# Timing of the sum-of-squares passes at the end of the first FFN, and the scheduling anchor that the output-projection weight splits leave for the memory preparation

A Trainium2 kernel in Tile, reviewed for correctness before it was run.

## The reference

~~~python
import math
import jax, jax.numpy as jnp
from jax import lax
import numpy as np
D_MODEL = 1024
BATCH = 1
SEQ = 512
DEPTH = 1
MEM_LEN = 256
EPS = 1e-6
SSD_HEADS = 16
SSD_HEAD_DIM = 64
SSD_WIDTH = SSD_HEADS * SSD_HEAD_DIM
SSD_GROUPS = 4
SSD_STATE = 128
CONV_WIDTH = 4
SSD_CHUNK = 128
CONV_CH = SSD_WIDTH + 2 * SSD_GROUPS * SSD_STATE
DA_HEADS = 8
DA_HEAD_DIM = 64
DA_V_DIM = 2 * DA_HEAD_DIM
DA_WIDTH = DA_HEADS * DA_V_DIM
Q_BLOCK = 128
NUM_BUCKETS = 32
MAX_DISTANCE = 128
IN_SIZES = (SSD_WIDTH, CONV_CH, SSD_HEADS, DA_WIDTH, DA_WIDTH, DA_WIDTH)
IN_WIDTH = SSD_WIDTH + CONV_CH + SSD_HEADS + 3 * DA_WIDTH
MIX_WIDTH = SSD_WIDTH + DA_WIDTH
CROSS_HEADS = 4
CROSS_HEAD_DIM = D_MODEL // CROSS_HEADS
D_FF = 2816
kernel_name = 'hymba_ssd_diffattn_macaron_layer'
def rms_norm(x, w):
    x32 = x.astype(jnp.float32)
    y = x32 * lax.rsqrt(jnp.mean(x32 * x32, axis=-1, keepdims=True) + EPS)
    return y.astype(x.dtype) * w
def swiglu(h, w_in, w_out):
    gate, up = jnp.split(h @ w_in, 2, axis=-1)
    return (jax.nn.silu(gate) * up) @ w_out
def split_sizes(u, sizes):
    idx, acc = [], 0
    for s in sizes[:-1]:
        acc += s
        idx.append(acc)
    return jnp.split(u, idx, axis=-1)
def causal_dwconv(u, w, b):
    y = lax.conv_general_dilated(u, w[:, None, :], window_strides=(1,),
                                 padding=[(CONV_WIDTH - 1, 0)],
                                 dimension_numbers=('NWC', 'WIO', 'NWC'),
                                 feature_group_count=u.shape[-1])
    return y + b
def ssd_scan(xh, dt, a, b_in, c_in):
    bsz, seqlen, nh, hp = xh.shape
    ng, ns = b_in.shape[2], b_in.shape[3]
    r = nh // ng
    nc = seqlen // SSD_CHUNK
    xdt = (xh * dt[..., None]).reshape(bsz, nc, SSD_CHUNK, ng, r, hp)
    la = (dt * a).reshape(bsz, nc, SSD_CHUNK, ng, r)
    bc = b_in.reshape(bsz, nc, SSD_CHUNK, ng, ns)
    cc = c_in.reshape(bsz, nc, SSD_CHUNK, ng, ns)
    la_cum = jnp.cumsum(la, axis=2)
    causal = jnp.tril(jnp.ones((SSD_CHUNK, SSD_CHUNK), dtype=bool))
    seg = la_cum[:, :, :, None] - la_cum[:, :, None, :]
    decay = jnp.exp(jnp.where(causal[None, None, :, :, None, None], seg, -jnp.inf))
    cb = jnp.einsum('bclgn,bcsgn->bclsg', cc, bc)
    y_diag = jnp.einsum('bclsg,bclsgr,bcsgrp->bclgrp', cb, decay, xdt)
    decay_to_end = jnp.exp(la_cum[:, :, -1:] - la_cum)
    chunk_states = jnp.einsum('bclgn,bclgr,bclgrp->bcgrpn', bc, decay_to_end, xdt)
    chunk_decay = jnp.exp(la_cum[:, :, -1])
    def step(state, inp):
        st, dec = inp
        return state * dec[..., None, None] + st, state
    init = jnp.zeros_like(chunk_states[:, 0])
    _, prev = lax.scan(step, init, (jnp.moveaxis(chunk_states, 1, 0),
                                    jnp.moveaxis(chunk_decay, 1, 0)))
    prev = jnp.moveaxis(prev, 0, 1)
    y_off = jnp.einsum('bclgn,bcgrpn,bclgr->bclgrp', cc, prev, jnp.exp(la_cum))
    return (y_diag + y_off).reshape(bsz, seqlen, nh, hp)
def rel_bucket(rel):
    n = jnp.maximum(-rel, 0)
    max_exact = NUM_BUCKETS // 2
    nf = jnp.maximum(n, 1).astype(jnp.float32)
    large = max_exact + (jnp.log(nf / max_exact) / math.log(MAX_DISTANCE / max_exact)
                         * (NUM_BUCKETS - max_exact)).astype(jnp.int32)
    large = jnp.minimum(large, NUM_BUCKETS - 1)
    return jnp.where(n < max_exact, n, large)
def diff_attention(q, k, v, lam, rel_bias):
    bsz, seqlen, nh, _, dh = q.shape
    nb = seqlen // Q_BLOCK
    scale = dh ** -0.5
    qb = jnp.moveaxis(q.reshape(bsz, nb, Q_BLOCK, nh, 2, dh), 1, 0)
    k_pos = jnp.arange(seqlen)
    def block(args):
        q_blk, i = args
        q_pos = i * Q_BLOCK + jnp.arange(Q_BLOCK)
        rel = k_pos[None, :] - q_pos[:, None]
        bias = jnp.transpose(rel_bias[rel_bucket(rel)], (2, 0, 1)).astype(jnp.float32)
        logits = jnp.einsum('bqhcd,bkhcd->bhcqk', q_blk, k,
                            preferred_element_type=jnp.float32) * scale
        logits = logits + bias[None, :, None]
        logits = jnp.where(rel[None, None, None] <= 0, logits, -jnp.inf)
        p = jax.nn.softmax(logits, axis=-1)
        w = p[:, :, 0] - lam * p[:, :, 1]
        return jnp.einsum('bhqk,bkhe->bqhe', w.astype(v.dtype), v,
                          preferred_element_type=jnp.float32)
    out = lax.map(block, (qb, jnp.arange(nb)))
    return jnp.moveaxis(out, 0, 1).reshape(bsz, seqlen, nh, 2 * dh)
def hybrid_mixer(h, w_in, conv_w, conv_b, dt_bias, a_log, d_skip, ssd_norm_w,
                 lq1, lk1, lq2, lk2, subln_w, rel_bias, w_out, lambda_init):
    bsz, seqlen, _ = h.shape
    z, xbc, dt_raw, q, k, v = split_sizes(h @ w_in, IN_SIZES)
    xbc = jax.nn.silu(causal_dwconv(xbc, conv_w, conv_b))
    xs, bs, cs = jnp.split(xbc, [SSD_WIDTH, SSD_WIDTH + SSD_GROUPS * SSD_STATE], axis=-1)
    dt = jax.nn.softplus(dt_raw.astype(jnp.float32) + dt_bias.astype(jnp.float32))
    a = -jnp.exp(a_log.astype(jnp.float32))
    xh = xs.reshape(bsz, seqlen, SSD_HEADS, SSD_HEAD_DIM).astype(jnp.float32)
    y = ssd_scan(xh, dt, a,
                 bs.reshape(bsz, seqlen, SSD_GROUPS, SSD_STATE).astype(jnp.float32),
                 cs.reshape(bsz, seqlen, SSD_GROUPS, SSD_STATE).astype(jnp.float32))
    y = y + d_skip.astype(jnp.float32)[:, None] * xh
    y = y.reshape(bsz, seqlen, SSD_WIDTH) * jax.nn.silu(z.astype(jnp.float32))
    yg = y.reshape(bsz, seqlen, SSD_GROUPS, SSD_WIDTH // SSD_GROUPS)
    yg = yg * lax.rsqrt(jnp.mean(yg * yg, axis=-1, keepdims=True) + EPS)
    y_ssd = yg.reshape(bsz, seqlen, SSD_WIDTH).astype(h.dtype) * ssd_norm_w
    q = q.reshape(bsz, seqlen, DA_HEADS, 2, DA_HEAD_DIM)
    k = k.reshape(bsz, seqlen, DA_HEADS, 2, DA_HEAD_DIM)
    v = v.reshape(bsz, seqlen, DA_HEADS, DA_V_DIM)
    lam = (jnp.exp(jnp.sum(lq1.astype(jnp.float32) * lk1.astype(jnp.float32)))
           - jnp.exp(jnp.sum(lq2.astype(jnp.float32) * lk2.astype(jnp.float32)))
           + lambda_init)
    o = diff_attention(q, k, v, lam, rel_bias)
    o = o * lax.rsqrt(jnp.mean(o * o, axis=-1, keepdims=True) + EPS)
    y_attn = (o.astype(h.dtype) * subln_w * (1.0 - lambda_init)).reshape(bsz, seqlen, DA_WIDTH)
    return jnp.concatenate([y_ssd, y_attn], axis=-1) @ w_out
def memory_cross_attention(h, mem_n, w_cq, w_ck, w_cv, w_co):
    bsz, seqlen, _ = h.shape
    mlen = mem_n.shape[1]
    q = (h @ w_cq).reshape(bsz, seqlen, CROSS_HEADS, CROSS_HEAD_DIM)
    k = (mem_n @ w_ck).reshape(bsz, mlen, CROSS_HEADS, CROSS_HEAD_DIM)
    v = (mem_n @ w_cv).reshape(bsz, mlen, CROSS_HEADS, CROSS_HEAD_DIM)
    logits = jnp.einsum('bqhd,bkhd->bhqk', q, k,
                        preferred_element_type=jnp.float32) * (CROSS_HEAD_DIM ** -0.5)
    p = jax.nn.softmax(logits, axis=-1)
    o = jnp.einsum('bhqk,bkhd->bqhd', p.astype(v.dtype), v).reshape(bsz, seqlen, D_MODEL)
    return o @ w_co
def setup_inputs(seed: int = 0) -> dict:
    key = jax.random.key(seed)
    ks = jax.random.split(key, 32)
    f32 = jnp.float32
    def nrm(k, shape, scale):
        return jax.random.normal(k, shape, f32) * scale
    def gain(k, shape):
        return 1.0 + 0.02 * jax.random.normal(k, shape, f32)
    L = DEPTH
    dt0 = jnp.exp(jax.random.uniform(ks[10], (L, SSD_HEADS), f32,
                                     math.log(1e-3), math.log(1e-1)))
    dt_bias = dt0 + jnp.log(-jnp.expm1(-dt0))
    a_log = jnp.log(jax.random.uniform(ks[11], (L, SSD_HEADS), f32, 1.0, 16.0))
    return {
        'x': jax.random.normal(ks[0], (BATCH, SEQ, D_MODEL), f32),
        'mem': jax.random.normal(ks[1], (BATCH, MEM_LEN, D_MODEL), f32),
        'norm_ffn1_w': gain(ks[2], (L, D_MODEL)),
        'ffn1_w_in': nrm(ks[3], (L, D_MODEL, 2 * D_FF), D_MODEL ** -0.5),
        'ffn1_w_out': nrm(ks[4], (L, D_FF, D_MODEL), D_FF ** -0.5),
        'norm_mix_w': gain(ks[5], (L, D_MODEL)),
        'w_in_mix': nrm(ks[6], (L, D_MODEL, IN_WIDTH), D_MODEL ** -0.5),
        'conv_w': nrm(ks[7], (L, CONV_WIDTH, CONV_CH), CONV_WIDTH ** -0.5),
        'conv_b': nrm(ks[8], (L, CONV_CH), 0.01),
        'dt_bias': dt_bias,
        'a_log': a_log,
        'd_skip': gain(ks[9], (L, SSD_HEADS)),
        'ssd_norm_w': gain(ks[12], (L, SSD_WIDTH)),
        'lambda_q1': nrm(ks[13], (L, DA_HEAD_DIM), 0.1),
        'lambda_k1': nrm(ks[14], (L, DA_HEAD_DIM), 0.1),
        'lambda_q2': nrm(ks[15], (L, DA_HEAD_DIM), 0.1),
        'lambda_k2': nrm(ks[16], (L, DA_HEAD_DIM), 0.1),
        'subln_w': gain(ks[17], (L, DA_V_DIM)),
        'rel_bias': nrm(ks[18], (NUM_BUCKETS, DA_HEADS), 0.2),
        'w_out_mix': nrm(ks[19], (L, MIX_WIDTH, D_MODEL), MIX_WIDTH ** -0.5),
        'norm_cross_w': gain(ks[20], (L, D_MODEL)),
        'norm_mem_w': gain(ks[21], (L, D_MODEL)),
        'w_cq': nrm(ks[22], (L, D_MODEL, D_MODEL), D_MODEL ** -0.5),
        'w_ck': nrm(ks[23], (L, D_MODEL, D_MODEL), D_MODEL ** -0.5),
        'w_cv': nrm(ks[24], (L, D_MODEL, D_MODEL), D_MODEL ** -0.5),
        'w_co': nrm(ks[25], (L, D_MODEL, D_MODEL), D_MODEL ** -0.5),
        'norm_ffn2_w': gain(ks[26], (L, D_MODEL)),
        'ffn2_w_in': nrm(ks[27], (L, D_MODEL, 2 * D_FF), D_MODEL ** -0.5),
        'ffn2_w_out': nrm(ks[28], (L, D_FF, D_MODEL), D_FF ** -0.5),
        'norm_final_w': gain(ks[29], (D_MODEL,)),
    }
def reference(x, mem, norm_ffn1_w, ffn1_w_in, ffn1_w_out, norm_mix_w, w_in_mix,
              conv_w, conv_b, dt_bias, a_log, d_skip, ssd_norm_w,
              lambda_q1, lambda_k1, lambda_q2, lambda_k2, subln_w, rel_bias,
              w_out_mix, norm_cross_w, norm_mem_w, w_cq, w_ck, w_cv, w_co,
              norm_ffn2_w, ffn2_w_in, ffn2_w_out, norm_final_w):
    for l in range(DEPTH):
        lambda_init = 0.8 - 0.6 * math.exp(-0.3 * l)
        x = x + 0.5 * swiglu(rms_norm(x, norm_ffn1_w[l]), ffn1_w_in[l], ffn1_w_out[l])
        x = x + hybrid_mixer(rms_norm(x, norm_mix_w[l]), w_in_mix[l], conv_w[l], conv_b[l],
                             dt_bias[l], a_log[l], d_skip[l], ssd_norm_w[l],
                             lambda_q1[l], lambda_k1[l], lambda_q2[l], lambda_k2[l],
                             subln_w[l], rel_bias, w_out_mix[l], lambda_init)
        x = x + memory_cross_attention(rms_norm(x, norm_cross_w[l]),
                                       rms_norm(mem, norm_mem_w[l]),
                                       w_cq[l], w_ck[l], w_cv[l], w_co[l])
        x = x + 0.5 * swiglu(rms_norm(x, norm_ffn2_w[l]), ffn2_w_in[l], ffn2_w_out[l])
    return rms_norm(x, norm_final_w)
_drawn_inputs = setup_inputs
def setup_inputs(seed=0):
    import zlib
    import numpy as np
    out = dict(_drawn_inputs(seed))
    spreads = {}
    factors = {'norm_ffn1_w': 5.14,
     'conv_b': 7.741,
     'd_skip': 7.157,
     'ssd_norm_w': 5.409,
     'lambda_k1': 3.642,
     'lambda_k2': 3.28,
     'subln_w': 6.868,
     'norm_cross_w': 8.0,
     'norm_mem_w': 8.0,
     'norm_ffn2_w': 8.0,
     'norm_final_w': 2.928}
    for name, (base, spread) in spreads.items():
        noise = np.random.default_rng([zlib.crc32(name.encode()), seed]).standard_normal(out[name].shape)
        drawn = base * np.exp(spread * noise) if base else spread * noise
        out[name] = __import__('jax').numpy.asarray(drawn.astype(out[name].dtype))
    for name, factor in factors.items():
        out[name] = (out[name] * factor).astype(out[name].dtype)
    return out
~~~

## The kernel before

This version passed the check below.

Parts that the change does not touch are left out, as marked.

~~~python
from contextlib import ExitStack, contextmanager
from itertools import chain, islice
import math
import numpy as np
import concourse.bass as bass
import concourse.tile as tile
from concourse import mybir
from concourse.masks import make_identity, make_upper_triangular
F32 = mybir.dt.float32
R32 = mybir.dt.float32r
AF = mybir.ActivationFunctionType
ALU = mybir.AluOpType
AX = mybir.AxisListType
P = 128
T = 512
D = 1024
KT = D // P
NF = 22
MEM = 256
EPS = 1e-6
NPLAIN = 6
THIRDS = ((0, 8), (8, 8), (16, 6))
THIRDS2 = ((0, 6), (6, 8), (14, 8))
NUM_BUCKETS = 32
MAX_DISTANCE = 128
RW = 640
NSLOT = 55
NHALF = 16
LEAD = 4
W = {"h0": 3.4, "hs": 3.3, "hv": 2.08, "hp": 6.75}
W |= {"g0": 8.28, "gc": 0.75, "gx": 0.92, "gb": 2.59, "gs": 0.51, "gt": 2.0, "gd": 6.9, "gy": 0.38, "gq": 11.02, "gn": 6.52}
W |= {"c0": 4.97, "cs": 3.0, "ct": 4.82}
SPLIT, AHEAD = 5, 2
MASKED = 8e30
B11, B12, B21, B22 = range(4)
LAMBDA_INIT = 0.8 - 0.6 * math.exp(-0.3 * 0)
C_FFN1, C_MIX, C_CROSS, C_MEM, C_FFN2, C_SSD = (8 * i for i in range(6))
C_CONVB = 48
C_CONVW = 64
C_SUBLN = 128
C_DSKIP = 129
NPAR = 137
class Order:
# ... lines 44 to 47 left out
    def add(self, gen):
        self.dense.append(gen)
    def spawn(self, gen, after=0.0):
        self.chains.append([self.t + after, gen])
    def step(self, c):
# ... lines 53 to 56 left out
    def run(self):
        blocked = None
        while self.dense or self.chains:
            ready = [c for c in self.chains if c[0] <= self.t]
            if ready:
                self.step(ready[0])
                continue
            if blocked is not None and blocked():
                blocked = None
            if self.dense and blocked is None:
                try:
                    blocked = next(self.dense[0])
# ... lines 69 to 74 left out
def body(tc, a, dbg=None):
# ... lines 76 to 78 left out
    cp = ctx.enter_context(tc.tile_pool(name="cp", bufs=1))
    wp = ctx.enter_context(tc.tile_pool(name="wp", bufs=3))
    sp = ctx.enter_context(tc.tile_pool(name="sp", bufs=NSLOT))
    tiny = ctx.enter_context(tc.tile_pool(name="tiny", bufs=6))
    acc_p = ctx.enter_context(tc.tile_pool(name="accp", bufs=4, space=bass.MemoryType.PSUM))
    aux_p = ctx.enter_context(tc.tile_pool(name="auxp", bufs=4, space=bass.MemoryType.PSUM))
    dram = ctx.enter_context(tc.tile_pool(name="dram", bufs=1, space=bass.MemoryType.DRAM))
# ... lines 86 to 89 left out
    def s2(s, dt=F32, shape=(P, T)):
        if math.prod(shape[1:]) <= T // 2:
            return sp.tile(list(shape), dt, tag="s1", name=nm(s), bufs=NHALF)
        return sp.tile(list(shape), dt, tag="s2", name=nm(s))
    def s4(s):
        return sp.tile([P, 4, T // 2], F32, tag=s, name=nm(s), bufs=1)
    def small(s, n, bufs=None):
        return tiny.tile([P, n], F32, tag=s, name=nm(s), bufs=bufs)
    def acc(s, shape=(P, T)):
        return acc_p.tile(list(shape), F32, tag="acc", name=nm(s))
    def aux(s, shape=(P, T)):
        return aux_p.tile(list(shape), F32, tag="aux", name=nm(s))
    def dump(name, t):
        if dbg and name in dbg:
            nc.sync.dma_start(dbg[name], t.bitcast(F32) if t.dtype == R32 else t)
    last, start, last_sum, recent, newest, newest_mm = [], [], [], [], [], []
    V, S, G = nc.vector, nc.scalar, nc.gpsimd
    od = Order()
    def mm(out, w, x, start, stop):
        od.t += (1 if w.dtype == R32 else 4) * (x.free_size() + 8) / 2400
        newest_mm[:] = [nc.tensor.matmul(out, w, x, start=start, stop=stop).ins]
    def transpose(out, x):
        od.t += 2 * (P + 8) / 2400
        nc.tensor.transpose(out, x, ident)
    def split_into(hi, lo, src, scale=None):
        if scale is None:
            return (
                S.activation(hi, src, AF.Copy),
                V.tensor_tensor(lo, src, hi.bitcast(F32), ALU.subtract),
            )
        return (
            S.activation(hi, src, AF.Copy, scale=scale),
            V.scalar_tensor_tensor(lo, src, scale, hi.bitcast(F32), ALU.mult, ALU.subtract),
        )
    def split(s, src, scale=None, half=False, n=T):
        if half:
            both = s2(s, R32, (P, 2, T // 2))
            hi, lo = both[:, 0], both[:, 1]
        else:
            hi, lo = s2(s + "h", R32, (P, n)), s2(s + "l", R32, (P, n))
        last[:] = [i.ins for i in split_into(hi, lo, src, scale)]
        return hi, lo
    def load_w(src, n=D):
        raw = wp.tile([P, n], F32, tag="wr", name=nm("wr"), bufs=6)
        nc.sync.dma_start(raw, src)
        hi = wp.tile([P, n], R32, tag="wh", name=nm("wh"))
        lo = wp.tile([P, n], R32, tag="wl", name=nm("wl"))
        with ExitStack() as after:
            for i in start:
                after.enter_context(tc.issue_after(i))
            recent[:] = [i.ins for i in split_into(hi, lo, raw)]
        return hi, lo
    @contextmanager
    def behind(ins):
        with ExitStack() as after:
            for i in ins:
                after.enter_context(tc.issue_after(i))
            yield
    H = T // 2
# ... lines 149 to 155 left out
    def sums_in_steps(b11, b21, b22, b12, pair=None):
        s31, s24 = s2("s31"), s2("s24")
        if pair is None:
            V.tensor_tensor(s31[:, :H], b11, b21, ALU.subtract)
            V.tensor_tensor(s31[:, H:], b21, b22, ALU.subtract)
        else:
            V.tensor_tensor(halves(s31), *pair, ALU.subtract)
        V.tensor_tensor(s24[:, :H], s31[:, H:], b11, ALU.subtract)
# ... lines 164 to 166 left out
        s24 = split("s24", s24)
        lo, hi = slice(0, H), slice(H, T)
        yield {S3: hl(s31, lo), S1: hl(s31, hi), S2: hl(s24, lo), S4: hl(s24, hi)}
    def block_sums(k0, gain, blocks):
        fe, fo = s2("fe"), s2("fo")
# ... lines 172 to 174 left out
    def of_halves(even, odd):
        lo, hi = slice(0, H), slice(H, T)
        return {"11": hl(even, lo), "12": hl(odd, lo), "22": hl(odd, hi)}
    def add_product(ps, w, xs, which, first, ks=None):
        wh, wl = w
        n = len(xs)
        for f in range(2):
            out = ps[:, f * H : (f + 1) * H]
            for kp in ks or range(n):
                wc = slice((f * n + kp) * P, (f * n + kp + 1) * P)
                xh, xl = xs[kp][which]
                for j, (a_, b_) in enumerate(((wh, xh), (wh, xl), (wl, xh))):
                    od.t += (H + 32) / 2400
                    newest_mm[:] = [nc.tensor.matmul(out, a_[:, wc], b_, start=first and f == 0 and kp == 0 and j == 0, stop=kp == n - 1 and j == 2, skip_group_check=True).ins]
                yield
    def raw_w(src, *more):
        raw = wp.tile([P, D], F32, tag="wr", name=nm("wr"), bufs=6)
        nc.sync.dma_start(raw, src)
        for m in more:
            last_sum[:] = [G.dma_start(raw, m, accum_op=ALU.add).ins]
        return raw
    def split_w(raw):
        hi = wp.tile([P, D], R32, tag="wh", name=nm("wh"))
        lo = wp.tile([P, D], R32, tag="wl", name=nm("wl"))
        newest[:] = [split_into(hi, lo, raw)[0].ins]
        return hi, lo
    def quad(xs, src, ready, fresh=False):
        b12, b11, b22, b21 = src[0], src[1], src[2], src[3]
        m1 = raw_w(b11)
        if ready:
            t, t2, m2, m7, m3 = raw_w(ready[0]), raw_w(ready[1]), raw_w(b21), raw_w(b12, b22), raw_w(b22)
            t4 = m2
        else:
            t, m3, m2, m7 = raw_w(b12, b11), raw_w(b22), raw_w(b21), raw_w(b12, b22)
            t2 = t4 = t
# ... lines 210 to 212 left out
        w1, w5 = split_w(m1), split_w(t)
        second = list(newest)
        if fresh:
            n = len(xs)
# ... lines 217 to 221 left out
            yield from add_product(e_ps, w5, xs, S1, False, range(n - 1, n))
        else:
            yield from add_product(a_ps, w1, xs, "11", True)
            with behind(second):
# ... lines 226 to 257 left out
    par = cp.tile([P, NPAR], F32, name="par")
    nc.sync.dma_start(par, a["par"])
    x, wa = [], []
    for k in range(KT):
        xk = cp.tile([P, T], F32, name=f"x{k}")
# ... lines 263 to 267 left out
    ident = cp.tile([P, P], F32, name="ident")
    make_identity(nc, ident)
    ones = cp.tile([P, P], F32, name="ones")
    V.memset(ones, 1.0)
    ones_r = cp.tile([P, P], R32, name="ones_r")
# ... lines 273 to 275 left out
    mhalf = cp.tile([P, 4], F32, name="mhalf")
    V.memset(mhalf, -0.5)
    euler = cp.tile([P, 1], F32, name="euler")
    V.memset(euler, math.e)
    tri = cp.tile([P, P], F32, name="tri")
    make_upper_triangular(nc, tri, val=1.0)
    triq = cp.tile([P, P], F32, name="triq")
# ... lines 283 to 289 left out
    def row_of(col, nb, first, second):
        ch = tiny.tile([P, nb], R32, tag="ch", name=nm("ch"))
# ... lines 292 to 295 left out
        for j, (eng, c) in enumerate(((first, ch.bitcast(F32)), (second, cl))):
            diag = s2("ndiag", R32, (P, nb, P))
            eng.tensor_tensor(diag, ident[:, None, :].to_broadcast([P, nb, P]), c[:, :, None].to_broadcast([P, nb, P]), ALU.mult)
            with behind(list(newest_mm)):
                mm(pr, ones_r, diag.rearrange("p a b -> p (a b)"), j == 0, j == 1)
        return pr
    class Stat:
# ... lines 303 to 306 left out
        def add(self, xk):
            if self.acc is None:
                self.acc = s2("nacc", shape=(P, self.n))
                S.activation(self.acc, xk, AF.Square)
            else:
                sq = s2("nsq", shape=(P, self.n))
                S.activation(sq, xk, AF.Square)
# ... lines 314 to 341 left out
    def gated(pg, pu, row, th, odd):
# ... lines 343 to 345 left out
        if odd:
            V.tensor_tensor(th[:, 3], pu[:, :H], gate[:, :H], ALU.mult)
            V.tensor_tensor(th[:, 2], pu[:, H:], gate[:, H:], ALU.mult)
        else:
            V.tensor_tensor(th[:, 0:2], halves(pu), halves(gate), ALU.mult)
    def ffn_quads(xs, wq, st, nq, made, places, sums=None, fresh=False):
        for q in range(nq):
            for out in quad(xs, next(wq), next(sums) if sums else None, fresh and q == 0):
                if out is None:
                    yield
# ... lines 356 to 365 left out
    BY_BLOCK = slice(0, None, 3), slice(1, 3)
    def block_tiles(g, n):
        def steps(th, blocks, apart):
            b11 = [s2("g11" + p_, R32, (P, H)) for p_ in "hl"]
            split_into(*b11, th[:, 0])
            blocks["11"] = tuple(b11)
            yield apart
            for sums in sums_in_steps(*(th[:, i] for i in range(4)), pair=(th[:, 0:2], th[:, 1:3])):
                blocks |= sums or {}
                yield apart
            raw = split("g", th[:, 2:4].rearrange("p a b -> p (a b)"))
            lo, hi = slice(0, H), slice(H, T)
            blocks |= {"22": hl(raw, lo), "12": hl(raw, hi)}
        def made(th):
            g.append({})
            if len(g) < n:
                od.spawn(steps(th, g[-1], 2.9), 2.9)
            else:
                for _ in steps(th, g[-1], 0.0):
                    pass
        return made
    def ffn_first(h, wa):
        ps = [acc("pa"), aux("pa"), acc("pa"), aux("pa")]
        for k in range(KT):
            for n in range(4):
                mm3(ps[n], wa[k], h[k], k == 0, k == KT - 1, wc=slice(n * P, (n + 1) * P))
            yield
        yield ps[0], ps[2]
        yield ps[1], ps[3]
    def ffn1(h, wa, at_out, each, done):
        xs = []
        wq, plain = iter(a["f1q"]), a["f1i"]
        def by_token():
            for k in range(KT):
                nc.sync.dma_start(x[k], a["xt"][k])
                yield 0.5
        for ti, (_, nf) in enumerate(THIRDS):
            g = []
            nq = nf // 2
            made = block_tiles(g, nq)
            if ti == 0:
                th, f = s4("th"), 0
                for ps in ffn_first(h, wa):
                    if ps is None:
                        yield
                    else:
                        gated(*ps, st1.row, th, f)
                        f += 1
                made(th)
                col4, ncol4 = small("col4", 4, bufs=1), small("ncol4", 4, bufs=1)
                V.tensor_scalar(col4, st1.col, 0.5, None, ALU.mult)
                V.tensor_scalar(ncol4, st1.col, -0.5, None, ALU.mult)
                for n in range(NPLAIN - 2):
                    blocks = of_halves(h[2 * n], h[2 * n + 1])
                    b11 = tuple(s2("h11" + p_, R32, (P, H)) for p_ in "hl")
                    for to, of in zip(b11, blocks["11"]):
                        S.activation(to, of.bitcast(F32), AF.Copy)
                    xs.append(block_sums(2 * n, C_FFN1, blocks | {"11": b11}))
                    pg, pu = acc("pg"), acc("pu")
                    yield from proj(pg, load_w(plain[n][0]), h)
                    yield from proj(pu, load_w(plain[n][1]), h)
                    if n % 2 == 0:
                        th = s4("th")
                    gated(pg, pu, st1.row, th, n % 2)
                    if n % 2:
                        made(th)
                h.clear()
                od.spawn(by_token(), 8.0)
                nq -= NPLAIN // 2
            yield from ffn_quads(xs, wq, st1, nq, made, BY_BLOCK)
            at_out(ti)
            yield from out_blocks(a[f"f1b{ti}"], None, g, col4, ncol4, each if ti == len(THIRDS) - 1 else None)
        done()
        banks = [acc, aux, acc, aux]
        yield from turn(1, banks)
        yield from turn(0, banks)
    st1 = Stat()
    h1, wa_s = [], []
    for k in range(KT):
        h1.append(make_h(k, C_FFN1))
        wa_s.append(split("wa", wa[k]))
    start.extend(last)
    with tc.issue_after(start[0]):
        for k in range(KT):
            st1.add(x[k])
    st_mix, h = Stat(), []
    def beside(ti):
        if ti == 0:
            od.spawn(lambdas())
        elif ti == 2:
            od.spawn(prepare())
            od.spawn(memory_in(hm), 1.0)
    squares = small("squares", 8, bufs=1)
    def square(tb, n):
        junk = s2("junk")
        S.activation(junk, x[4 * n + tb], AF.Square, accum_out=squares[:, 4 * n + tb : 4 * n + tb + 1])
    def fin1():
        od.spawn(normed(st_mix, C_MIX, h, squares), 2.0)
        od.spawn(block_sums_in_dram(), 10.0)
    od.spawn(st1.finish(), 18.0)
    od.add(ffn1(h1, wa_s, beside, square, fin1))
    nlam = cp.tile([P, 1], F32, name="nlam")
    wsub = cp.tile([P, 1], F32, name="wsub")
    dskh = cp.tile([P, 8], F32, name="dskh")
    rel_d = dram.tile([8, RW], F32, name="rel_d")
    rel_z = dram.tile([8, P, RW + 1], F32, name="rel_z")
    def lambdas():
        lamv = cp.tile([P, 4, 64], F32, name="lamv")
        nc.sync.dma_start(lamv, a["lam"].partition_broadcast(P))
        yield 8.0
        lamp = small("lamp", 64, bufs=2)
        lsum = small("lsum", 2, bufs=1)
        for j in range(2):
            V.tensor_tensor(lamp, lamv[:, 2 * j, :], lamv[:, 2 * j + 1, :], ALU.mult)
            V.reduce_sum(lsum[:, j : j + 1], lamp, axis=AX.X)
        yield 4.0
        lexp = small("lexp", 2, bufs=1)
        G.tensor_tensor(lexp, euler[:, 0:1].to_broadcast([P, 2]), lsum, ALU.pow)
        yield 4.0
        V.tensor_tensor(nlam, lexp[:, 1:2], lexp[:, 0:1], ALU.subtract)
        V.tensor_scalar(nlam, nlam, -LAMBDA_INIT, None, ALU.add)
        V.tensor_scalar(wsub, par[:, C_SUBLN : C_SUBLN + 1], 1.0 - LAMBDA_INIT, None, ALU.mult)
        V.tensor_scalar(dskh, par[:, C_DSKIP : C_DSKIP + 8], 0.5, None, ALU.mult)
    def prepare():
        rel_sb = small("rel_sb", 8, bufs=1)[:NUM_BUCKETS]
        nc.sync.dma_start(rel_sb, a["rel_bias"])
        hot = [s2("hot", shape=(NUM_BUCKETS, H)) for _ in range(2)]
        for i in range(2):
            nc.sync.dma_start(hot[i], a["hot"][:, i * H : (i + 1) * H])
        rel_far = small("rel_far", 64, bufs=1)[:8]
        V.memset(rel_far, MASKED)
        yield 9.0
        prel = aux("prel", (8, T))
        for i in range(2):
            mm(prel[:, i * H : (i + 1) * H], rel_sb, hot[i], True, True)
        for c in range(T, RW, 64):
            S.dma_start(rel_d[:, c : c + 64], rel_far)
        yield 1.5
        for i in range(2):
            S.activation(hot[i][:8], prel[:, i * H : (i + 1) * H], AF.Copy, scale=-8.0)
        yield 2.0
        for i in range(2):
            S.dma_start(rel_d[:, i * H : (i + 1) * H], hot[i][:8])
        yield 6.0
        S.dma_start(rel_z[:, :, :RW], rel_d[:, None, :].to_broadcast([8, P, RW]))
    def bc_c(t):
        return t[:, None, :].to_broadcast([P, 4, 16])
    def flat(t):
        return t.rearrange("p a b -> p (a b)")
    def col64(s):
        return cp.tile([P, 4, 16], F32, name=s)
    cum, cdec, dend, dth = col64("cum"), col64("cdec"), col64("dend"), col64("dth")
    cum_d = dram.tile([64, P], F32, name="cum_d")
    def steps_dense():
        wdt = s2("wdt", shape=(P, KT, 16))
        nc.sync.dma_start(wdt, a["wdt"])
        wdts = s2("wdts", R32, (P, KT, 2, 16))
        S.activation(wdts[:, :, 0, :], wdt, AF.Copy)
        V.tensor_tensor(wdts[:, :, 1, :], wdt, wdts[:, :, 0, :].bitcast(F32), ALU.subtract)
        pdt = acc("pdt", (32, T))
        for k in range(KT):
            for j in range(2):
                mm(pdt, wdts[:, k].rearrange("p a b -> p (a b)"), h[k][j], k == 0 and j == 0, k == KT - 1 and j == 1)
            yield
        od.spawn(steps(pdt), 0.0)
    def steps(pdt):
        dtf = s2("dtf", shape=(32, T))
        S.activation(dtf, pdt, AF.Copy)
        ii = s2("ii", shape=(32, 16))
        nc.gpsimd.dma_start(ii, a["ii"])
        hb = s2("hb", shape=(P, 2, 16))
        nc.gpsimd.dma_start(hb, a["hb"].partition_broadcast(P))
        yield 4.5
        pdk = aux("pdk", (P, 4, 16))
        for c in range(4):
            mm(pdk[:, c, :], dtf[:, c * P : (c + 1) * P], ii, True, True)
        dtr, dta, dtz, dte, dtp, la = (s2("dt", shape=(P, 4, 16)) for _ in range(6))
        V.tensor_tensor(dtr, pdk, bc_c(hb[:, 0]), ALU.add)
        S.activation(dta, dtr, AF.Abs)
        S.activation(dte, dta, AF.Exp, scale=-1.0)
        V.tensor_scalar(dtz, dte, 2.0, None, ALU.add)
        V.reciprocal(dtz, dtz)
# ... lines 548 to 582 left out
    def values(hg):
        pv = [acc("pv") for _ in range(4)]
        for kk in range(4):
            w = load_w(a["wv"][hg, kk])
            if kk < 3:
                order = [(k2, tb) for k2 in range(2) for tb in range(4)]
            else:
                order = [(k2, tb) for tb in range(4) for k2 in range(2)]
            for k2, tb in order:
# ... lines 592 to 599 left out
    def queries_keys(hd):
# ... lines 601 to 609 left out
        kq = split("k", pk)
        od.spawn(head(hd, q, kq, biases.pop(hd)), W["h0"])
    def head(hd, q, kq, bias):
        es, w0, w1 = {}, {}, {}
# ... lines 614 to 637 left out
        def turn(j):
# ... lines 639 to 642 left out
            if n <= T // 2:
                both = s2("wt", R32, (P, 2, n))
                w0[j], w1[j] = both[:, 0], both[:, 1]
            else:
                w0[j], w1[j] = s2("wt", R32, (P, n)), s2("wt", R32, (P, n))
            split_into(w0[j], w1[j], pt[:, :n])
        for s in range(6):
            if s < 4:
# ... lines 651 to 690 left out
    def out_attn(hg, o0, o1, prep=False):
# ... lines 692 to 694 left out
        for o in range(o0, o1):
            po = acc("pm")
            yield from proj(po, ws.get(o) or load_w(a["woa"][hg, o], 4 * P), heads)
            V.tensor_tensor(x[o], x[o], po, ALU.add)
            if prep and len(wcv) < 2:
                wcv.append(load_w(a["wcv"][len(wcv)]))
        if o1 == KT:
# ... lines 702 to 718 left out
    def group_dense(g):
        bc, xs, zs = [], [], []
        if g == 3:
            od.spawn(memory_prep(hm2, 3.0, 4, nc.gpsimd), 1.0)
        yield from xbc_tile(8 + g, bc)
        yield from xbc_tile(12 + g, bc)
        for j in range(2):
            yield from xbc_tile(2 * g + j, xs)
        od.spawn(group(g, bc[0], bc[1], xs, zs), W["g0"])
        for j in range(2):
            ps = acc("pz")
# ... lines 730 to 736 left out
    def group(g, bt, ct, xs, zs):
# ... lines 738 to 767 left out
        for c in range(3):
# ... lines 769 to 771 left out
            if c == 0:
                S.activation(sc, pst, AF.Copy)
            else:
                V.tensor_tensor(
                    sc.rearrange("p (h e) -> p h e", e=64),
# ... lines 777 to 785 left out
        for j in range(2):
# ... lines 787 to 789 left out
            for hh in range(2):
# ... lines 791 to 797 left out
                V.tensor_tensor(r, r, cbm, ALU.mult)
            yield W["gd"] + (W["gt"] if j == 0 else 0.0)
            pf = aux("pf")
            with behind(list(newest_mm)):
                for c in range(1, 4):
                    mm(pf[:, c * P : (c + 1) * P], st[c - 1][:, j * P : (j + 1) * P], ct[:, c * P : (c + 1) * P], True, True)
# ... lines 804 to 846 left out
    def memory_in(dst):
# ... lines 848 to 852 left out
        for k in range(KT):
            mk = mem[k // 2][:, k % 2]
            with behind(recent):
                st_mem.add(mk)
                dst.append(split("hm", mk, par[:, C_MEM + k : C_MEM + k + 1], True))
# ... lines 858 to 860 left out
    def memory_prep(dst, apart=2.0, ahead=KT, queue=nc.sync):
        mem = [memory_tile(k, queue) for k in range(ahead)]
        for k in range(KT):
            if k + ahead < KT:
                mem.append(memory_tile(k + ahead, queue))
            with behind(recent):
                dst.append(split("hm", mem[k], par[:, C_MEM + k : C_MEM + k + 1], True))
            yield apart
    def memory_keys():
# ... lines 870 to 875 left out
        hm.clear()
        od.spawn(keys_apart(pairs), 1.0)
        yield lambda: len(h) == KT
    def keys_apart(pairs):
        for ps in pairs:
            kf = s2("ckf", shape=(P, 2, MEM))
            V.tensor_tensor(kf, ps, st_mem.row[:, None, :].to_broadcast([P, 2, MEM]), ALU.mult)
            hi, lo = (s2("ck", R32, (P, 2, MEM)) for _ in range(2))
            split_into(hi, lo, kf)
            ck.extend((hi[:, j], lo[:, j]) for j in range(2))
            yield 2.5
    def memory_values():
# ... lines 888 to 891 left out
        for k in range(KT - 2):
            w = wcv[k] if k < len(wcv) else load_w(a["wcv"][k])
            for tb, n in banks:
                part(k, w, tb, n)
# ... lines 896 to 920 left out
    def upd_c(o, po):
# ... lines 922 to 925 left out
        if o == KT - 1:
            h.clear()
            od.spawn(islice(st_c.finish(), 1), 3.0)
    hm, hm2 = [], []
    od.add(memory_keys())
# ... lines 931 to 948 left out
    def cross_dense(hd):
# ... lines 950 to 952 left out
        q = [split("cq", ps[j], 0.0625) for j in range(2)]
        od.spawn(cross(hd, q), W["c0"])
    def cross(hd, q):
        pth = [None, None]
# ... lines 957 to 969 left out
                e = es[s] = s2("ce", shape=(P, 2, MEM))
                for i in range(2):
                    S.activation(e[:, i], ps[:, i], AF.Exp, bias=mx[:, i : i + 1], scale=col[:, i : i + 1], accum_out=sm[:, i : i + 1])
                rc = small("crc", 2)
                V.reciprocal(rc, sm)
                for i in range(2):
                    V.tensor_scalar(e[:, i], e[:, i], rc[:, i : i + 1], None, ALU.mult)
                yield W["cs"]
            if s > 0:
                e = es[s - 1]
                pt = aux("cpt", (P, 2, 2 * P))
                for kb in range(2):
                    for i in range(2):
                        transpose(pt[:, kb, i * P : (i + 1) * P], e[:, i, kb * P : (kb + 1) * P])
                pth[s - 1] = split("pth", pt.rearrange("p a b -> p (a b)"))
                yield W["ct"]
        for j in range(2):
            po = aux("pco")
            f = 2 * hd + j
            for i2 in range(2):
                for kb in range(2):
                    mm3(po[:, i2 * 256 : i2 * 256 + 256], cv[kb][f // 4], pth[i2], kb == 0, kb == 1, wc=slice((f % 4) * P, (f % 4 + 1) * P), xc=slice(kb * 256, kb * 256 + 256))
            oc[f] = split("oc", po)
    st_2, xs_2, half = Stat(), [], {}
    def upd_2(o, po):
        V.tensor_tensor(x[o], x[o], po, ALU.add)
        gain = par[:, C_FFN2 + o : C_FFN2 + o + 1]
        if o % 2:
            h, l = split("hm", x[o], gain)
            half["12"], half["22"] = hl((h, l), slice(0, H)), hl((h, l), slice(H, T))
            xs_2.append(block_sums(o - 1, C_FFN2, dict(half)))
        else:
            half["11"] = [s2("h11" + p_, R32, (P, H)) for p_ in "hl"]
            split_into(*half["11"], x[o][:, :H], gain)
        st_2.add(x[o])
        dump(f"x3_{o}", x[o])
        if o == 4:
            od.spawn((0.5 for _ in turn(0)), 1.0)
        if o == KT - 1:
            od.spawn(st_2.finish(8.0), 5.0)
    for hd in range(4):
        od.add(cross_dense(hd))
    od.add(out_proj(oc, a["wco"], lambda: all(y is not None for y in oc), upd_2))
    def turn(n, banks=None):
        pt = [bank("pxf") for bank in banks or [aux] * 4]
        for j in range(4):
            for tb in range(4):
                transpose(pt[tb][:, j * P : (j + 1) * P], x[4 * n + j][:, tb * P : (tb + 1) * P])
        for tb in range(4):
            S.activation(x[4 * n + tb], pt[tb], AF.Copy)
            yield
    isum = [[dram.tile([P, D], F32, name=f"isum{g}{t}") for t in range(2)] for g in range(NF // 2)]
    wsum = [[dram.tile([P, nf // 2 * T], F32, name=f"wsum{c}{t}") for t in range(4)] for c, (_, nf) in enumerate(THIRDS2)]
    def block_sums_in_dram():
        jobs = []
        for c, (f0, nf) in enumerate(THIRDS2):
            gs = range(f0 // 2, (f0 + nf) // 2)
            jobs += [(isum[g][0], a["f2q"][g][0], a["f2q"][g][1]) for g in gs]
            jobs += [(isum[g][1], a["f2q"][g][2], isum[g][0]) for g in gs]
            blocks, sums = a[f"f2b{c}"], wsum[c]
            for t, (to, more) in enumerate(((blocks[B12], blocks[B11]), (blocks[B12], blocks[B22]), (blocks[B22], sums[0]), (blocks[B21], sums[2]))):
                for k in range(0, nf // 2 * T, D):
                    ks = slice(k, min(k + D, nf // 2 * T))
                    jobs.append((sums[t][:, ks], to[:, ks], more[:, ks]))
        for n in range(len(jobs) + LEAD):
            if n < len(jobs):
                nc.sync.dma_start(jobs[n][0], jobs[n][1])
                yield 5.0
            if n >= LEAD:
                to, _, more = jobs[n - LEAD]
                G.dma_start(to, more, accum_op=ALU.add, max_dma_last_dim=4 * D)
                yield 9.0
    def out_blocks(blocks, sums, g, col4, ncol4, each=None, finale=None, clean=True):
        n = len(g)
        parts = [(k, min(k + 2, n)) for k in range(0, n, 2)]
        def fetch(of, part):
            raw = wp.tile([P, (part[1] - part[0]) * T], F32, tag="wr", name=nm("wr"), bufs=6)
            nc.sync.dma_start(raw, of[:, part[0] * T : part[1] * T])
            return raw
        def weights(of, part, raw=None):
            if raw is None:
                raw = of(part) if callable(of) else fetch(of, part)
            w = raw.shape[1]
            hi = wp.tile([P, w], R32, tag="wh", name=nm("wh"))
            lo = wp.tile([P, w], R32, tag="wl", name=nm("wl"))
            split_into(hi, lo, raw)
            return hi, lo
        def some(ps, w, which, part, t, first):
            ts = slice(t * P, (t + 1) * P)
            for k in range(*part):
                (wh, wl), (gh, gl) = w, g[k][which]
                ws = slice((k - part[0]) * T, (k - part[0] + 1) * T)
                for j, (a_, b_) in enumerate(((gh, wh), (gl, wh), (gh, wl))):
                    od.t += (T + 8) / 2400
                    newest_mm[:] = [nc.tensor.matmul(ps, a_[:, ts], b_[:, ws], start=first and k == 0 and j == 0, stop=k == n - 1 and j == 2, skip_group_check=True).ins]
                yield
        def product(ps, of, which, first=False):
            for part in parts:
                w = weights(of, part)
                for t in range(2):
                    yield from some(ps[t], w, which, part, t, first)
        def update(tb, half_, src, sign=1, done=True):
            col = (col4 if sign > 0 else ncol4)[:, tb : tb + 1]
            V.scalar_tensor_tensor(x[4 * half_ + tb], src, col, x[4 * half_ + tb], ALU.mult, ALU.add)
            if each is not None and done:
                each(tb, half_)
        bank = [acc, aux]
        a_ps = [bank[t]("oa") for t in range(2)]
        e_ps = [bank[t]("oe") for t in range(2)]
        b_ps = [bank[t]("ob") for t in range(2)]
        if clean:
            nc.tensor.matmul(b_ps[1], ones_r, ones_r[:, None, :].to_broadcast([P, 4, P]), start=True, stop=True)
        t_raw = {}
        def added(of, more):
            def make(part):
                raw = fetch(of, part)
                G.dma_start(raw, more[:, part[0] * T : part[1] * T], accum_op=ALU.add)
                return raw
            return make
        def t1(part):
            t_raw[part] = added(blocks[B12], blocks[B11])(part)
            return t_raw[part]
        def t2(part):
            more = fetch(blocks[B22], part)
            V.tensor_tensor(t_raw[part], t_raw[part], more, ALU.add)
            return t_raw[part]
        def b21(part):
            later[part] = fetch(blocks[B21], part)
            return later[part]
        later = {}
        here = sums is None
        if here:
            sums = [t1, added(blocks[B12], blocks[B22]), t2, lambda part: t_raw[part]]
        both = [product(a_ps, blocks[B11], "11", True), product(e_ps, sums[0], S1, True)]
        for _ in parts:
            for m in both:
                for _ in range(2 * 2):
                    if next(m, 1) is None:
                        yield
        for m in both:
            yield from m
        u2 = []
        for t in range(2):
            S.activation(b_ps[t], a_ps[t], AF.Copy)
        for t in range(2):
            update(t + 2, 1, e_ps[t], 1, False)
        yield from product(b_ps, sums[2], S2)
        for t in range(2):
            u2.append(s2("u2"))
            S.activation(u2[t], b_ps[t], AF.Copy)
            V.tensor_tensor(e_ps[t], e_ps[t], u2[t], ALU.subtract)
        yield from product(a_ps, b21 if here else blocks[B21], "12")
        for part in later:
            V.tensor_tensor(t_raw[part], t_raw[part], later[part], ALU.add)
        later.clear()
        for t in range(2):
            update(t, 0, a_ps[t])
        yield from product(b_ps, sums[1], S3)
        for t in range(2):
            update(t + 2, 1, b_ps[t], -1)
        if finale is None:
            yield from product(e_ps, blocks[B22], S4)
            for t in range(2):
                update(t, 1, e_ps[t])
            yield from product(b_ps, sums[3], "22")
            for t in range(2):
                update(t + 2, 0, b_ps[t])
            return
        with tc.manual_schedule(engines={mybir.EngineType.DVE, mybir.EngineType.Activation}):
            yield from at_last(parts, blocks, sums, e_ps, b_ps, fetch, weights, some, update, finale)
    def at_last(parts, blocks, sums, e_ps, b_ps, fetch, weights, some, update, store):
        first, second = parts
        s4, t4 = ([fetch(of, part) for part in parts] for of in (blocks[B22], sums[3]))
        ws = [weights(None, part, raw) for part, raw in zip(parts, s4)]
        wt = [weights(None, first, t4[0])]
        for w, part in zip(ws, parts):
# ... lines 1146 to 1158 left out
    def ffn2():
# ... lines 1160 to 1162 left out
        def norm(tb, n):
# ... lines 1164 to 1166 left out
            if tb not in sq:
                V.tensor_scalar(v, ss, 1.0 / D, EPS, ALU.mult, ALU.add)
            else:
                V.scalar_tensor_tensor(v, ss, 1.0 / D, sq[tb], ALU.mult, ALU.add)
            V.tensor_tensor(xt, xt, gain[n], ALU.mult)
# ... lines 1172 to 1176 left out
        def store(tb):
# ... lines 1178 to 1180 left out
            nc.sync.dma_start(a["out"][tb][:, T:], x[4 + tb])
            (nc.sync if tb < 3 else S).dma_start(a["out"][tb][:, :T], x[tb])
        for c, (_, nf) in enumerate(THIRDS2):
            g = []
# ... lines 1185 to 1191 left out
            if at_end:
                for n in range(2):
                    gain.append(s2("gain"))
                    G.dma_start(gain[n], a["final"][n].partition_broadcast(P))
            yield from out_blocks(a[f"f2b{c}"], wsum[c], g, col4, ncol4, *((norm, store) if at_end else (None, None)), clean=c == 0)
    od.add(turn(1))
    od.add(ffn2())
# ... lines 1199 to 1209 left out
def layout(i):
# ... lines 1211 to 1219 left out
    for n, s in (("1", "ffn1"), ("2", "ffn2")):
        wi = tiles(i[f"{s}_w_in"][0]).reshape(2 * NF, P, KT // 2, 2, P)
        f0 = NPLAIN if n == "1" else 0
        quads = [
            np.stack([wi[u + f : u + f + 2, :, :, k].transpose(1, 0, 2, 3).reshape(P, D) for k in range(2) for u in (NF, 0)])
# ... lines 1225 to 1229 left out
        wo = i[f"{s}_w_out"][0]
        for t, (f0, nf) in enumerate(THIRDS if n == "1" else THIRDS2):
            part = wo[f0 * P : (f0 + nf) * P]
            part = part.reshape(nf // 2, 2, P, 2, T).transpose(1, 3, 2, 0, 4)
# ... lines 1234 to 1262 left out
def kernel(**inputs):
# ... lines 1264 to 1267 left out
    for name, v in layout({k: np.asarray(v) for k, v in inputs.items()}).items():
        arrays[f"in_{name}"] = v
        aps[name] = nc.dram_tensor(f"in_{name}", v.shape, mybir.dt.from_np(v.dtype), kind="ExternalInput").ap()
    aps["out"] = nc.dram_tensor("out", (4, P, D), F32, kind="ExternalOutput").ap()
# ... lines 1272 to 1276 left out
~~~

## The change

The squares that feed the mixer's norm are moved off the instant of each residual update. Most become small chains that start two modelled microseconds later, so that ScalarE can serve the weight splits of the next block product first, while the last two stay inline because the transposes follow at once. The output-projection weight splits are also recorded in `recent`, so that the memory preparation running beside them queues behind the current weights and not behind weights split long before. The arithmetic is meant to stay the same.

~~~diff
--- before.py
+++ after.py
@@ -456,10 +456,16 @@
             od.spawn(prepare())
             od.spawn(memory_in(hm), 1.0)
     squares = small("squares", 8, bufs=1)
     def square(tb, n):
+        if n == 0 and tb > 1:
+            list(square_of(tb, n))
+        else:
+            od.spawn(square_of(tb, n), 2.0)
+    def square_of(tb, n):
         junk = s2("junk")
         S.activation(junk, x[4 * n + tb], AF.Square, accum_out=squares[:, 4 * n + tb : 4 * n + tb + 1])
+        yield 0.0
     def fin1():
         od.spawn(normed(st_mix, C_MIX, h, squares), 2.0)
         od.spawn(block_sums_in_dram(), 10.0)
     od.spawn(st1.finish(), 18.0)
@@ -1051,9 +1057,9 @@
                 raw = of(part) if callable(of) else fetch(of, part)
             w = raw.shape[1]
             hi = wp.tile([P, w], R32, tag="wh", name=nm("wh"))
             lo = wp.tile([P, w], R32, tag="wl", name=nm("wl"))
-            split_into(hi, lo, raw)
+            recent[:] = [i.ins for i in split_into(hi, lo, raw)]
             return hi, lo
         def some(ps, w, which, part, t, first):
             ts = slice(t * P, (t + 1) * P)
             for k in range(*part):
~~~

## The check

The check is the build for the chip, then a run in the instruction-level simulator with its race detector on. The run must end, and the outputs must be finite and agree with the reference within bounds. The ways it can end:

A. it passes
B. a data race: two accesses to the same memory (SBUF, PSUM or DRAM) that nothing orders, a PSUM bank conflict among them
C. a semaphore race: a wait that different increments can meet, or an increment or clear that is not ordered with a wait and can change what the wait sees
D. deadlock or hang: instructions wait on each other for ever, whether the build finds the cycle, the simulator stops, or the run times out
E. NaN or inf turns up in an output or on the way
F. wrong values: finite, but they differ from the reference by more than the check allows
G. a read of memory that was never written or still holds another tile's data, or an access out of bounds
H. the build refuses the kernel: no space, an operand or instruction that the hardware rules do not allow, or a check of the builder such as low-precision accumulation
I. the chip stops the program with an error

## The review, before the run

**Do all squares read `x` before it is overwritten?** This is the main risk. `turn(1, banks)` and `turn(0, banks)` write transposed data into `x[4 * n + tb]`. Tile orders accesses as they are traced, so a square traced after `turn` would read the wrong layout without any race.

`each` is passed only for the last third, where `nf` is 6, so `n = len(g) = 3` and `parts` is (0,2), (2,3). One `product` makes 3 × 2 trips of `some`. Each trip adds 3 × 520/2400 = 0.65 µs to `od.t` and then yields, giving 3.9 µs per product.

The updates that call `each`, in order:
- (0,0) and (1,0), followed by the S3 product, 3.9 µs.
- (2,1) and (3,1), followed by the S4 product, 3.9 µs.
- (0,1) and (1,1), followed by the "22" product, 3.9 µs.
- (2,0) and (3,0), followed by no product. These are exactly `n == 0 and tb > 1`, and they run inline through `list(square_of(tb, n))`.

A chain due after 2.0 µs is ready at the fourth yield, at 2.6 µs. `run` steps every ready chain before it advances the dense generator. Every delayed square is therefore traced inside the next product, before `done()` and both turns.

**Is `x` final when squared?** Tiles (2,1) and (3,1) are updated twice, and the first update has `done=False`. The other six are updated once. Nothing writes those tiles between the update and the delayed square.

**Are all columns of `squares` written?** Inline writes cover 2 and 3. Chains cover 0, 1, 6, 7, 4 and 5. `normed` is spawned later, in `fin1`, with a further 2.0 µs, so all eight writes precede its reads.

**Chain protocol.** `square_of` does its work before `yield 0.0`. Its chain then either ends on the next step or is dropped, and both are harmless. `od.spawn(gen, after)` matches the signature.

**Slots.** `junk` is one 512-wide tile of tag `s2` (55 slots), released after one activation. At that point the visible `s2` holders are about 18 tiles of `g`, eight `hm` and some memory tiles. The activations `xs` held by the quads were last read before `out_blocks`. Delaying `junk` adds no long-lived tile.

**The new `recent`.** `split_into` returns two instructions, and `load_w` already stores them in this way. Slice assignment changes the enclosing list, so there is no local-name fault. `behind(recent)` in `memory_in` enters its contexts around `st_mem.add` and `split`, and the targets are already traced. Every new edge thus points backwards in the trace, on the same engine. Such edges carry no data dependency and remove none, so races should be unaffected.

**Could those edges close a cycle through slots?** This deserves the least trust. An `hm` split now waits for a recent weight split, which needs a `wr` tile (6 slots) and `wh`/`wl` (3 each). A cycle needs a weight split to wait for that memory work, for instance for a slot that memory tiles occupy. The `hm` tiles are `s2`, since `half=True` gives P×2×256. The statistics tiles are 256 wide and fall in `s1`. The allocation of the `mem` tiles is not shown. If they shared `wr`, four of them plus the two held in `t_raw` would fill all six slots, and a later fetch could wait on an `hm` split queued behind that fetch's own split. Their width and the helper conventions point to `s2`/`s1`, which the weight splits never allocate. `wh`/`wl` are freed by earlier-traced matmuls that do not read `hm`.

**PSUM and the final section.** No matmul, bank or start flag changes. `at_last` sets `recent` inside the manual schedule, but no visible code reads it afterwards.

**Numerics.** The operations and operands are the same, and each column is still one `accum_out`.

Chances: A 91%, B 1%, C 1%, D 4%, E 0.5%, F 1.5%, G 0.5%, H 0.5%, I 0%.

Forecast: A

## The result

The version passed the check. It also gave the right result on a Trainium2 chip.

## An earlier try

An earlier version of this change gave wrong values:

~~~text
output 0 (1, 512, 1024): relative error 1.245e-01 (under 2e-2 is asked for); farthest at (0, 105, 126): -3.3777740001678467 for -9.067693710327148
~~~

From that version to this one:

~~~diff
--- before.py
+++ after.py
@@ -451,19 +451,22 @@
     st_mix, h = Stat(), []
     def beside(ti):
         if ti == 0:
             od.spawn(lambdas())
         elif ti == 2:
             od.spawn(prepare())
             od.spawn(memory_in(hm), 1.0)
     squares = small("squares", 8, bufs=1)
     def square(tb, n):
-        od.spawn(square_of(tb, n), 0.0 if n == 0 and tb > 1 else 4.0)
+        if n == 0 and tb > 1:
+            list(square_of(tb, n))
+        else:
+            od.spawn(square_of(tb, n), 2.0)
     def square_of(tb, n):
         junk = s2("junk")
         S.activation(junk, x[4 * n + tb], AF.Square, accum_out=squares[:, 4 * n + tb : 4 * n + tb + 1])
         yield 0.0
     def fin1():
         od.spawn(normed(st_mix, C_MIX, h, squares), 2.0)
         od.spawn(block_sums_in_dram(), 10.0)
     od.spawn(st1.finish(), 18.0)
     od.add(ffn1(h1, wa_s, beside, square, fin1))
~~~

## Which parts matter

Each of these was run through the same check:

- the change without its part at lines 460 to 462 (from `junk = s2("junk")`) of the kernel before: passed the check
- the change without its part at lines 1055 to 1055 (from `split_into(hi, lo, raw)`) of the kernel before: passed the check

## Why

**The delayed squares against the turns.** A read and a write of one tile keep the order in which the code traces them. The question is therefore whether each square is traced before `S.activation(x[4 * n + tb], pt[tb], AF.Copy)` in `turn` replaces token rows with transposed features.

In the last third `n` is 3, so one `product` makes six trips. Each trip adds 3 × 520/2400 = 0.65 µs to `od.t` and yields, which makes 3.9 µs in all. `run` steps every ready chain before it advances the dense work. A chain spawned with 2.0 is thus traced at the fourth yield, at 2.6 µs.

The tight pair is (0,1) and (1,1), which are `x[4]` and `x[5]`. Only the "22" product stands between their updates and the turns. With 2.0 they are traced with two trips to spare.

**The slip that breaks it.** The earlier try spawned these squares with 4.0, and 4.0 is more than 3.9. At the last yield of the "22" product the two chains are not yet due. No yield follows until `turn(1, banks)` has traced its sixteen transposes, which add 16 × 2 × 136/2400 = 1.8 µs, and its first copy, into `x[4]`.

At that first yield both chains run. The square of `x[4]` then sums features over tokens, while `x[5]` still holds token rows. By this count only column 4 of `squares` is wrong, which is the second half of the width for tokens 0 to 127.

The reported worst error is at token 105, inside that block. The sum is finite and the access is ordered, so nothing but the comparison shows it.

The other delayed squares have a further product behind them. With 4.0 they are ready at 4.55 µs, in the first trip of that next product.

**The last two squares.** (2,0) and (3,0) are `x[2]` and `x[3]`; of the two turns it is `turn(0, banks)` that overwrites them. By this reading the earlier 0.0 spawn was also early enough for them: they would be traced at the first yield of `turn(1, banks)`. `list(square_of(tb, n))` traces them before the turns and needs no such count. No run separates this line from the change of 4.0 to 2.0.

**The reader of `squares`.** All eight columns are traced before `normed`, which `done()` spawns with a further 2.0 µs.

**`recent` in `weights`.** `recent[:] = [i.ins for i in split_into(hi, lo, raw)]` fills the shared list with one ScalarE and one VectorE instruction, both already traced. `with behind(recent):` then adds edges from later memory work back to them on the same engine. These edges only hold work back. A deadlock from them would need a weight split to wait for that memory work, for instance for a slot it holds, and the passing build shows no such cycle.

**The part runs.** The change without its delayed squares passed, and so did the change without the new `recent`. Neither part is needed for right values; both concern when work is issued.

**Not settled.** `step`, `memory_tile` and `normed` are left out above. Chains that run matmuls also advance `od.t`, so the 0.1 µs miss is counted from the dense work alone. No run above dumps `squares`; that column 4 alone was wrong is not run.

## On a chip

The run on a Trainium2 chip gave the right result, so the values are not left open for that run. Whether the later squares and the new anchor make the kernel faster is open, and nothing shown measures it.

## The review in hindsight

The forecast was right. The deciding step was the count under the first heading: six trips of 0.65 µs make 3.9 µs per product, and "A chain due after 2.0 µs is ready at the fourth yield, at 2.6 µs", followed by the list of updates that shows a product after each delayed square.

No run shows a step of the review wrong, but one limit was left unstated. The review called the overwrite "the main risk" and the slot cycle the place that "deserves the least trust", and gave D 4% against 1.5% for F. Its own numbers held a near edge: counting the dense work alone, any delay above 3.9 µs puts the square of `x[4]` after the first copy of `turn(1, banks)`, and the earlier try with 4.0 gave wrong values. It worked out the readiness but never stated that limit.

## What to carry to other kernels

When a read is moved into a delayed chain and its tile is later rewritten in place, count the modelled time from the spawn to the last yield before the rewrite, and keep the delay below it. Do this for each spawn against the first rewrite of its own tile, and count what other chains add to the clock as well. For `x[4]` here the dense work left 3.9 µs; the version with 2.0 passed and the one with 4.0 gave wrong values. Under automatic ordering a read traced too late is an ordered read of the wrong contents, so look for it as wrong values and not as a race.
